# A change to a kernel

A Trainium2 kernel in raw Bass. Each change is traced through the code before it is run; then its result is given, and at the end why.

## The inputs

From the reference program:

~~~python
D_MODEL = 2048
BATCH = 1
SEQ = 256
DEPTH = 1
DEC_BATCH = 8
DEC_SEQ = 4
PAST_LEN = 256
PAGE_SIZE = 128
MIX_WIDTH = D_MODEL
A_WIDTH = MIX_WIDTH // 2
HEAD_DIM = 128
A_HEADS = A_WIDTH // HEAD_DIM
A_KV_HEADS = 2
IDX_HEADS = 16
IDX_DIM = 64
TOPK_MAX = 256
ATT_BLOCK = 128
NUM_BUCKETS = 32
MAX_DISTANCE = 128
B_WIDTH = MIX_WIDTH // 4
B_HEADS = 4
B_DV = B_WIDTH // B_HEADS
B_DK = B_DV // 2
GATE_RANK = 16
GATE_TEMP = 16.0
GLA_CHUNK = 64
C_WIDTH = MIX_WIDTH - A_WIDTH - B_WIDTH
C_GROUPS = 4
C_GROUP_DIM = C_WIDTH // C_GROUPS
GMLP_CHUNK = 128
FF_DIM = ((8 * D_MODEL // 3 + 255) // 256) * 256
PLE_DIM = 256
EPS = 1e-6
PROJ_SIZES = (A_HEADS * HEAD_DIM, A_KV_HEADS * HEAD_DIM, A_KV_HEADS * HEAD_DIM,
              IDX_HEADS * IDX_DIM, IDX_DIM, IDX_HEADS,
              B_HEADS * B_DK, B_HEADS * B_DK, B_WIDTH, GATE_RANK, B_WIDTH,
              C_WIDTH, C_WIDTH)
PROJ_TOTAL = sum(PROJ_SIZES)
kernel_name = "hybrid_dsa_gla_gmlp_decode_step"
~~~

The reference program's inputs, by name, type and shape:

~~~text
x_prompt: float32 [1, 256, 2048]
x_sample: float32 [8, 4, 2048]
cache_k: float32 [1, 20, 128, 2, 128]
cache_v: float32 [1, 20, 128, 2, 128]
cache_idx_k: float32 [1, 20, 128, 64]
state_gla: float32 [1, 8, 4, 64, 128]
page_table: int32 [8, 2]
p_prompt: float32 [1, 1, 256, 256]
p_sample: float32 [1, 8, 4, 256]
g_mix: float32 [1, 2048]
w_in: float32 [1, 2048, 5216]
q_norm_g: float32 [1, 128]
k_norm_g: float32 [1, 128]
rel_bias: float32 [32, 8]
w_gate_b: float32 [1, 16, 256]
b_gate_b: float32 [1, 256]
g_out_b: float32 [1, 128]
g_v_c: float32 [1, 512]
w_spatial: float32 [1, 4, 128, 128]
b_spatial: float32 [1, 4, 128]
w_out: float32 [1, 2048, 2048]
g_ffn: float32 [1, 2048]
w_ffn_gate: float32 [1, 2048, 5632]
w_ffn_up: float32 [1, 2048, 5632]
w_ffn_down: float32 [1, 5632, 2048]
g_ple: float32 [1, 2048]
w_ple_gate: float32 [1, 2048, 2048]
w_ple_proj: float32 [1, 256, 2048]
~~~

## The kernel

This version passes the check below. Parts that the changes do not touch are left out, as marked.

~~~python
from contextlib import ExitStack, contextmanager
import numpy as np
import concourse.bass as bass
from concourse import mybir
F32 = mybir.dt.float32
F32R = mybir.dt.float32r
I32 = mybir.dt.int32
U32 = mybir.dt.uint32
ALU = mybir.AluOpType
ACT = mybir.ActivationFunctionType
AX = mybir.AxisListType
P = 128
D = 2048
KT = D // P
SEQ, NB, NS = 256, 8, 4
TS = NB * NS
T = SEQ + TS
HD, NH, NG = 128, 8, 2
# ... lines 19 to 23 left out
BH, BDK, BDV, RANK = 4, 64, 128, 16
FF, PLE = 5632, 256
EPS = 1e-6
GATE_TEMP = 16.0
NBUCKET, MAXDIST = 32, 128
ROW_Q, ROW_RB, ROW_UC, ROW_K, ROW_V, ROW_KI, ROW_KD, ROW_QI = 0, 8, 12, 16, 18, 20, 21, 22
ROW_QB, ROW_KB, ROW_VB, ROW_VC = 30, 32, 34, 38
# ... lines 31 to 37 left out
N_OUT = D // P
# ... lines 39 to 42 left out
NSLOT = 4
GK = KT + PLE // P
NEG, MARK, TOP, BIG = -3.0e38, float(np.float32(-3.39e38)), 3.0e38, 1.0e30
DMAX = PAST + NS - 1
NDIST = 388
# ... lines 48 to 103 left out
    71: [("vn_nat", 0)],
    72: [("spatial", 0)],
    73: [("past", 0)],
    74: [("gate_rows", 0), ("outputs", 0)],
    76: [("out_norm", 0), ("gelu_u", 0)],
    77: [("state_s", 0)],
    78: [("gelu_u", 1)],
    79: [("state_s", 1), ("first_rows", 0)],
    80: [("gelu_u", 2)],
# ... lines 113 to 119 stand in the diff
        out[name] = (rows, at, cols)
        at += cols
    return out, at
def constants():
    where, total = const_columns()
    c = np.zeros((P, total), np.float32)
    def put(name, a):
        rows, at, cols = where[name]
        c[:rows, at:at + cols] = np.asarray(a, np.float32).reshape(rows, cols)
    p = np.arange(P)
    put("ident", np.eye(P))
    s, t = p[:, None], p[None, :]
    put("lev", np.stack([(s // (2 * L) == t // (2 * L)) & (s % (2 * L) < L) & (t % (2 * L) >= L)
                         for L in LEVELS], 1))
    put("tril", s <= t)
    b, i = np.arange(TS) // NS, np.arange(TS) % NS
    same = b[:, None] == b[None, :]
    put("wsm", (s // NS == t // NS) & (s <= t))
    scan = np.ones((P, T))
    scan[:, 0] = 0
    scan[:, SEQ::NS] = 0
    put("scan", scan)
    z, e, j, tq = p // 64, p % 64 // 32, p % 32 // NS, p % NS
    put("e16", p[:, None] == (2 * j + e)[None, :])
    put("wbm", ((b[None, None, :] == 2 * np.arange(NB // 2)[None, :, None] + z[:, None, None])
                & (i[None, None, :] == tq[:, None, None])) * (ID ** -0.5 * IH ** -0.5))
    adm = same & (i[None, :] <= i[:, None])
    put("adm", np.tile(adm, (4, 1)))
    put("admneg", np.tile(np.where(adm, 0.0, NEG), (4, 1)))
    rb, rt, rh = np.arange(P) // 32, np.arange(P) % 32 // NH, np.arange(P) % NH
    pb, pi, own = p % TS // NS, p % NS, p // TS == p % TS // (2 * NS)
    put("ex", np.stack([own[:, None] & (pb[:, None] == (4 * x + rb)[None, :]) & (pi[:, None] == rt[None, :])
                        for x in range(2)], 1) * BIG)
    put("eb", (p[:, None] < 2 * TS) & (p[:, None] % TS == (rt * NH + rh)[None, :]))
    put("blk", (p % TS // NS)[:, None] == np.arange(NB)[None, :])
    dist = np.maximum(DMAX - np.arange(NDIST), 0)
    half = NBUCKET // 2
# ... lines 157 to 163 stand in the diff
        self.eng, self.sem, self.n = eng, sem, 0
    def __call__(self, ins):
        self.n += 1
        ins.then_inc(self.sem, 1)
        self.eng.wait_ge(self.sem, self.n)
    @contextmanager
    def each(self, i, count, per):
        base, k = self.n, [0]
        def link(ins):
            k[0] += 1
            ins.then_inc(self.sem, 1)
            self.eng.wait_ge(self.sem, i * per + (base + k[0]))
        yield link
        assert k[0] == per, (k[0], per)
        self.n = base + per * count
def build_layer(nc, a, o):
    es = ExitStack()
    with es:
        def sb(name, shape, dt=F32, ctx=es):
            return ctx.enter_context(nc.sbuf_tensor(name, shape, dt))
        sems = {}
        def S(name):
            if name not in sems:
                sems[name] = es.enter_context(nc.semaphore(name))
            return sems[name]
        RW = 9 * P
        raw = sb("w_raw", [P, NSLOT, RW])
        whi = sb("w_hi", [P, NSLOT, RW], F32R)
        wlo = sb("w_lo", [P, NSLOT, RW], F32R)
# ... lines 193 to 195 left out
        gains = sb("gains", [P, 3, KT])
# ... lines 197 to 199 left out
        sq_hi = sb("sq_hi", [P, 2 * T], F32R, ctx=sq_ctx)
        sq_lo = sb("sq_lo", [P, 2 * T], F32R, ctx=sq_ctx)
# ... lines 202 to 205 left out
        tmp1, tmp2, tmp3 = tmp[:, 0, :], tmp[:, 1, :], tmp[:, 2, :]
        epsc = sb("epsc", [P, 1])
        epsw = sb("epsw", [P, 1])
        x_hi = sb("x_hi", [P, KT, T], F32R)
        x_lo = sb("x_lo", [P, KT, T], F32R)
# ... lines 211 to 214 left out
        proj = sb("proj", [P, N_ROWS, T], ctx=proj_ctx)
        def beneath(name, shape):
            with ExitStack() as own:
                return sb(name, shape, F32R, ctx=own)
        choice_r = beneath("choice_r", [P, 3 * P])
        where, n_const = const_columns()
        consts = sb("consts", [P, n_const], ctx=proj_ctx)
        C = {n: consts[0:r, at:at + cols] for n, (r, at, cols) in where.items()}
        bias_p = sb("bias_p", [P, NH, SEQ], ctx=proj_ctx)
        bias_r = beneath("bias_r", [P, T])
        bias_s = sb("bias_s", [P, T], ctx=proj_ctx)
        bias_n = sb("bias_n", [2 * TS, NS], ctx=proj_ctx)
        vnat = sb("vnat", [P, 3, NG * HD], ctx=proj_ctx)
        wi_n = sb("wi_n", [P, 2, IH], ctx=proj_ctx)
        sc = sb("sc", [P, 2, SEQ], ctx=proj_ctx)
        top8 = sb("top8", [P, 8], ctx=proj_ctx)
        chosen_s = beneath("chosen_s", [P, T])
        sc_s = sb("sc_s", [P, T + 7], ctx=proj_ctx)
        top8s = sb("top8s", [P, 8], ctx=proj_ctx)
        sm = sb("sm", [P, 20], ctx=proj_ctx)
        wgb = sb("wgb", [P, 256], ctx=proj_ctx)
        lg2 = sb("lg2", [P, 4, T], ctx=proj_ctx)
        la, lsp = lg2[:, 0:2, :], lg2[:, 2:4, :]
        bc = sb("bc", [P, 2, T], ctx=proj_ctx)
        dd = sb("dd", [P, 2, 2, T], ctx=proj_ctx)
        ebs = sb("ebs", [P, 2, TS], ctx=proj_ctx)
        qes = sb("qes", [P, 2, NB, 32], ctx=proj_ctx)
        att = sb("att", [P, 2, 4, P], ctx=proj_ctx)
        att_c = sb("att_c", [P, 2, 2, P], ctx=proj_ctx)
        att_s = sb("att_s", [P, BH * TS], ctx=proj_ctx)
        ix_ctx = ExitStack()
        rl = [sb(f"rl{tt}", [P, 4, P * (tt + 1)], ctx=ix_ctx) for tt in range(2)]
        rl_s = sb("rl_s", [P, NB // 2, T], ctx=ix_ctx)
# ... lines 248 to 254 stand in the diff
        soft_s = sb("soft_s", [P, T + 3 * P], ctx=proj_ctx)
        proj_ctx.close()
        x_f = proj[:, 0:KT, :]
        SQ = ROW_QI + 3
        qk = proj[:, ROW_QI:ROW_QI + 8, :].rearrange("p (z n r) t -> p z n r t", z=2, n=2)
        qe, ke = qk[:, 0], qk[:, 1]
        kdm = proj[:, ROW_QI:ROW_QI + 2, :].rearrange("p a t -> p (a t)")[:, 0:NB * BDK]\
            .rearrange("p (b n) -> p b n", b=NB)
        prob, pt = soft[:, 0:NR * SEQ], soft[:, NR * SEQ:2 * NR * SEQ]
# ... lines 264 to 270 left out
        def rows(first, last):
            return proj[:, first:last, :].rearrange("p a t -> p (a t)")
# ... lines 273 to 275 left out
        s0 = [rows(r, r + 4)[:, 0:8 * BDV].rearrange("p (b r v) -> p b r v", b=4, r=2) for r in (ROW_K, ROW_VC)]
# ... lines 277 to 287 left out
        n_hi = sb("n_hi", [P, KT, T], F32R)
        h = sb("h", [P, KT, T])
        n_lo = sb("n_lo", [P, KT, T], F32R)
# ... lines 291 to 294 left out
        out_hi = [m0_hi[:, k, :] if k < M0 else m_hi[:, k, :] for k in range(KT)]
        out_lo = [m0_lo[:, k, :] if k < M0 else m_lo[:, k, :] for k in range(KT)]
        p_hi = m_hi[:, 2:4, :]
        p_lo = m_lo[:, 0:2, :]
        acc = es.enter_context(nc.psum_tensor("acc", [P, 2, 512], F32))
        px = es.enter_context(nc.psum_tensor("px", [P, 6, 512], F32))
        table = nc.dram_tensor("bias_table", [NH, NCOPY, NDIST], F32, kind="Internal").ap()
        halves = (KT // 2, KT // 2)
        phases = [("in", N_IN, halves, a["w_in"], 0), ("out", N_OUT, halves, a["w_out"], 0)]
        for hf in range(HALVES):
            phases += [(f"up{hf}", 2 * FH, halves, a["w_gu"], hf * 2 * FH),
                       (f"down{hf}", N_OUT, (6, 5, 6, 5), a["w_down"], hf * 2 * N_OUT)]
        phases += [("ple", N_OUT, (GK // 2, GK // 2), a["w_ple"], 0)]
        stream, tile0, g0, n_tiles = {}, {}, 0, 0
        for name, n, parts, src, first in phases:
            stream[name] = (g0, n, parts, src, first)
            tile0[name] = n_tiles
            g0 += n * len(parts)
            n_tiles += n
        following = {x[0]: y[0] for x, y in zip(phases, phases[1:])}
        loaded = [S(f"w_loaded{s}") for s in range(NSLOT)]
        def chunk(name, i, c):
            g0, n, parts, src, first = stream[name]
            per, in_row = 2 * len(parts), min(len(parts), 2)
            if isinstance(i, int) and i * per + c >= n * len(parts):
                return chunk(following[name], 0, i * per + c - n * len(parts))
            part = c % len(parts)
            row, k0 = i * (per // in_row) + (first + c // in_row), sum(parts[:part])
            if name == "in":
                row = SOURCE[row]
            return i * per + (g0 + c), (g0 + c) % NSLOT, row, k0, parts[part], i * (per // NSLOT) + (g0 + c) // NSLOT, src
        def exists(name, i, c):
            g0, n, parts, src, first = stream[name]
            return name in following or not isinstance(i, int) or i * 2 * len(parts) + c < n * len(parts)
        def load_chunk(sp, name, i, c):
            G, slot, row, k0, kt, nth, src = chunk(name, i, c)
            at = k0 % (src.shape[2] // P)
            merged = src is a["w_in"] and row == MISC_TILE
            if not isinstance(G, int) or G >= NSLOT:
                sp.wait_ge(S("w_lo_done"), G - (NSLOT - 1))
            if merged:
                dst = raw[:, slot, 0:kt * P].rearrange("p (k n) -> p k n", n=P)
                low, high = [src[r, :, at * P:(at + kt) * P].rearrange("p (k n) -> p k n", n=P) for r in (MISC_TILE, KI_TILE)]
                sp.dma_start(dst[:, :, 0:ID], low[:, :, 0:ID]).then_inc(S(f"misc_loaded{slot}"), 16)
                sp.dma_start(dst[:, :, ID:P], high[:, :, ID:P]).then_inc(loaded[slot], 16)
                return
            sp.dma_start(raw[:, slot, 0:kt * P], src[bass.ds(row, 1), :, at * P:(at + kt) * P].rearrange("o p n -> (o p) n"))\
                .then_inc(loaded[slot], 16)
        def load_phase(sp, name):
            g0, n, parts, src, first = stream[name]
            with sp.Fori(0, n // 2) as i:
                for c in range(2 * len(parts)):
                    load_chunk(sp, name, i, c)
        def split_hi(act, name, i, c):
# ... lines 349 to 352 left out
            if not isinstance(G, int) or G >= NSLOT:
                act.wait_ge(S("w_used"), G - (NSLOT - 1))
# ... lines 355 to 367 left out
        def tile_done(name, i, j):
            g0, n, parts, src, first = stream[name]
            return i * (2 * len(parts)) + (g0 + (j + 1) * len(parts))
        def paced_round(eng, name, split, evict, i):
            n_parts = len(stream[name][2])
            for j in range(2):
                for q in range(n_parts):
                    if q == n_parts - 1:
                        evict(i, j)
                    if exists(name, i, j * n_parts + q + NSLOT):
                        split(eng, name, i, j * n_parts + q + NSLOT)
        def paced(eng, name, split, evict, start=0):
            rounds_ = stream[name][1] // 2
            with eng.Fori(start, rounds_ - 1) as i:
                paced_round(eng, name, split, evict, i)
            paced_round(eng, name, split, evict, rounds_ - 1)
        def row_of(ap, k):
            return ap[k] if isinstance(ap, list) else ap[:, k, :]
        def products(out, slot, k0, kt, m_hi_, m_lo_, first=True, last=True, at=0):
            for k in range(kt):
                w_h = whi[:, slot, (at + k) * P:(at + k + 1) * P]
                w_l = wlo[:, slot, (at + k) * P:(at + k + 1) * P]
                nc.tensor.matmul(out, w_h, row_of(m_hi_, k0 + k), start=first and k == 0, stop=False)
                nc.tensor.matmul(out, w_h, row_of(m_lo_, k0 + k), start=False, stop=False)
                ins = nc.tensor.matmul(out, w_l, row_of(m_hi_, k0 + k), start=False, stop=last and k == kt - 1)
            return ins
# ... lines 394 to 399 left out
        def do(stages, half):
            for stage, arg in TIMETABLE.get(half, ()):
                if stage in stages:
                    stages[stage](arg)
        def norm_sums(n):
            bank = 0 if n < 5 else 2
            return px[:, bank:bank + 2, :].rearrange("p b t -> p (b t)")
        levels = [P] + LEVELS
        def index_bank(tt):
# ... lines 409 to 414 stand in the diff
        def blocks(ap, n):
            L, w = levels[n], (T if levels[n] <= NS // 2 else SEQ)
            v = ap[:, :, 0:w].rearrange("p r (b l) -> p r b l", l=2 * L)
            return v[:, :, :, 0:L], v[:, :, :, L:2 * L], w // (2 * L), L
        @block.sync
        def _(sp):
            for k0, k1, parts in BEGIN:
                sp.dma_start(x_f[:, k0:k1, :], a["xT"][:, k0:k1, :]).then_inc(S(f"x_loaded{k0}"), 16)
                for t, c in parts:
                    sp.dma_start(quarter(raw, t, c), a["w_in"][SOURCE[t], :, 4 * c * P:4 * (c + 1) * P])\
                        .then_inc(loaded[2 * (c // 2) + t] if c % 2 else S(f"w_quarter{t}{c}"), 16)
            sp.dma_start(small[:, 0:9], a["small"]).then_inc(S("small_loaded"), 16)
# ... lines 427 to 433 stand in the diff
                load_chunk(sp, "in", c // NSLOT, c % NSLOT)
                if c == 3 * NSLOT + 1:
                    sp.wait_ge(S("acc_read"), kept(ROW_KI))
                    sp.dma_start(proj[0:ID, ROW_KD, :], proj[ID:P, ROW_KI, :]).then_inc(S("ki_copied"), 16)
            load_phase(sp, "out")
            for hf in range(HALVES):
                load_phase(sp, f"up{hf}")
                if hf == 0:
                    sp.dma_start(p_f[:, :, :], a["pT"]).then_inc(S("p_loaded"), 16)
                load_phase(sp, f"down{hf}")
            load_phase(sp, "ple")
            for m0, m1 in ((0, 8), (8, 12), (12, 14), (14, 15)):
                sp.wait_ge(S("y_ready"), m1)
                sp.dma_start(o["yT"][:, m0:m1, :], h[:, m0:m1, :]).then_inc(S("y_stored"), 16)
            for c, done, n in ((0, S("y_first"), 1), (T // 2, S("y_ready"), N_OUT)):
                sp.wait_ge(done, n)
                sp.dma_start(o["yT"][:, N_OUT - 1, c:c + T // 2], h[:, N_OUT - 1, c:c + T // 2]).then_inc(S("y_stored"), 16)
            sp.wait_ge(S("y_stored"), 16 * 6)
        @block.gpsimd
        def _(pool):
            link = Steps(pool, S("pool_step"))
            nc.gpsimd.memset(epsc[:, :], EPS)
            nc.gpsimd.memset(ones[:, :], 1.0).then_inc(S("ones_ready"), 1)
# ... lines 457 to 462 stand in the diff
            nc.gpsimd.dma_start(pages[:, :], a["pages"]).then_inc(S("pages_loaded"), 16)
            pool.wait_ge(S("pages_loaded"), 16)
            def page(b, n):
                return pool.value_load(pages[0:1, b * NPG + n:b * NPG + n + 1], min_val=0, max_val=NPOOL - 1)
            pool.wait_ge(S("x_ready"), KT)
            pool.wait_ge(S("x_sq"), 2)
            for b in range(NB):
                for n in range(NPG):
                    src = a["cache_ik"][bass.ds(page(b, n), 1), :, :].rearrange("o p n -> (o p) n")
                    pool.dma_start(ki_s[:, b, n * PAGE:(n + 1) * PAGE], src).then_inc(S("ki_pages"), 16)
            def read_bias(dst, first, rows_, keys):
                src = bass.AP(tensor=table.tensor, offset=first, ap=[[NDIST - 1, rows_], [NCOPY * NDIST, NH], [1, keys]])
# ... lines 475 to 497 left out
            pool.wait_ge(S("att_zero"), 1)
# ... lines 499 to 514 left out
            two, low = slice(0, 2 * TS), slice(TS, 2 * TS)
            link(nc.gpsimd.tensor_copy(bias_s[two, PAST:T].rearrange("p (b i) -> p b i", b=NB),
                                       bias_n[:, :].unsqueeze(1).broadcast_to([2 * TS, NB, NS])))
            link(nc.gpsimd.tensor_copy(prob_s[two, :].bitcast(F32R), bias_s[two, :]))
            link(nc.gpsimd.tensor_tensor(bias_r[low, :], bias_s[low, :], prob_s[low, :], ALU.subtract))
            link(nc.gpsimd.tensor_copy(bias_r[0:TS, :], bias_s[0:TS, :]))
# ... lines 521 to 540 left out
            nc.gpsimd.tensor_tensor(ws, ws, C["tril"].unsqueeze(1).broadcast_to([P, 4, P]), ALU.mult)
            nc.gpsimd.tensor_tensor(wss, wss, C["wsm"], ALU.mult)\
# ... lines 543 to 547 left out
            pool.dma_start(s0[0], a["state"][:, 0:4, :, :]).then_inc(S("s0_loaded"), 16)
# ... lines 549 to 552 left out
            pool.dma_start(s0[1], a["state"][:, 4:8, :, :]).then_inc(S("s0_loaded"), 16)
            pool.wait_ge(S("kdn_ready"), 1)
            pool.wait_ge(S("level_s_read"), 1)
            nc.gpsimd.tensor_tensor(kdm, kdn_s.unsqueeze(1).broadcast_to([P, NB, BDK]),
                                    C["blk"].unsqueeze(2).broadcast_to([P, NB, BDK]), ALU.mult).then_inc(S("kdm_ready"), 1)
# ... lines 558 to 560 left out
            pool.dma_start(o["gla_s"][:, 0:4, :, :], s0[0]).then_inc(S("state_stored"), 16)
# ... lines 562 to 567 left out
            pool.dma_start(o["gla_s"][:, 4:8, :, :], s0[1]).then_inc(S("state_stored"), 16)
            for nth, name in enumerate(["out", f"down{HALVES - 1}"]):
                pool.wait_ge(S("ms_mm"), nth + 1)
                link(nc.gpsimd.memset(ssq[:, :], 0.0))
                with pool.Fori(0, KT) as m, link.each(m, KT, 1) as lk:
# ... lines 573 to 576 left out
                    pool.wait_ge(S("ssq_added"), m + (nth * KT + 1))
        @block.scalar
        def _(act):
            link = Steps(act, S("act_step"))
# ... lines 581 to 585 left out
            def keep_raw(t):
                act.wait_ge(S("w_used"), 6 if t == 2 else 3 + t)
# ... lines 588 to 592 left out
            for k0, k1, parts in BEGIN:
# ... lines 594 to 596 left out
                for t, c in parts:
                    act.wait_ge(loaded[2 * (c // 2) + t] if c % 2 else S(f"w_quarter{t}{c}"), 16)
                    done, _ = quarter_hi(t, c)
                    A(quarter(whi, t, c), quarter(raw, t, c), ACT.Copy).then_inc(done, 4 if (t, c) == (1, 3) else 1)
# ... lines 601 to 612 left out
            act.wait_ge(S("consts_loaded"), 32)
# ... lines 614 to 616 left out
            def bias_out(_):
                act.wait_ge(S("btab_ready"), 1)
                act.dma_start(table, btab[:, :].unsqueeze(1).broadcast_to([NH, NCOPY, NDIST])).then_inc(S("table_written"), 16)
            def index(q):
                act.wait_ge(S("idx_mm"), q + 1)
                for tt in range(2):
                    if q:
                        act.wait_ge(S("rl_free"), 2 * q - 1 + tt)
                    bank = index_bank(tt)
# ... lines 626 to 763 left out
            act.wait_ge(S("w_used"), 2 * N_IN)
# ... lines 765 to 780 left out
            for hf in range(HALVES):
                def gate(i, j):
                    if j == 0:
                        act.wait_ge(S("acc_read"), i * 2 + (tile0[f"up{hf}"] + 1))
                        nc.scalar.activation(tmp2, tmp1, ACT.Silu).then_inc(S("gate_ready"), 1)
# ... lines 786 to 790 left out
            nc.scalar.activation(p_hi, p_f[:, :, :], ACT.Copy).then_inc(S("p_hi_ready"), 1)
            def sigmoid(i, j):
                act.wait_ge(S("acc_read"), i * 2 + (tile0["ple"] + j + 1))
                nc.scalar.activation(tmp2, tmp1, ACT.Sigmoid).then_inc(S("ple_gate"), 1)
# ... lines 795 to 797 left out
        def _(dve):
            link = Steps(dve, S("dve_step"))
            V = nc.vector
            for k0, k1, parts in BEGIN:
                for k in range(k0, k1):
                    dve.wait_ge(S("x_hi_ready"), k + 1)
                    V.scalar_tensor_tensor(x_lo[:, k, :], x_f[:, k, :], gains[:, 0, k:k + 1],
                                           x_hi[:, k, :].bitcast(F32), ALU.mult, ALU.subtract).then_inc(S("x_ready"), 1)
                for t, c in parts:
                    dve.wait_ge(*quarter_hi(t, c))
                    done, _ = quarter_lo(t, c)
                    V.tensor_tensor(quarter(wlo, t, c), quarter(raw, t, c), quarter(whi, t, c).bitcast(F32), ALU.subtract)\
                        .then_inc(done, 1)
# ... lines 811 to 815 left out
            def keep(t):
                dve.wait_ge(S("w_used"), 2 * t + 2)
                V.tensor_tensor(proj[:, ORDER[t], :], acc[:, (t + 1) % 2, 0:T], rstd[:, :], ALU.mult).then_inc(S("acc_read"), 1)
# ... lines 819 to 840 left out
            def weights(_):
# ... lines 842 to 844 left out
                V.tensor_tensor(wb[:, :, :], px[:, 3, 64:64 + TS].unsqueeze(1).broadcast_to([P, NB // 2, TS]),
                                C["wbm"].rearrange("p (b t) -> p b t", b=NB // 2), ALU.mult).then_inc(S("weights_done"), 1)
# ... lines 847 to 855 left out
            def bias_table(_):
                dve.wait_ge(S("btab_mm"), 1)
                V.tensor_copy(btab[:, :], px[0:NH, 2, 0:NDIST]).then_inc(S("btab_ready"), 1)
# ... lines 859 to 892 left out
            def pick_s(arg):
                r0, r1 = arg
                if r0 == 0:
                    dve.wait_ge(S("att_zero"), 1)
# ... lines 897 to 943 left out
            def scale_q(_):
                V.tensor_scalar(qb, qb, BDK ** -0.5, None, ALU.mult).then_inc(S("qb_scaled"), 1)
# ... lines 946 to 952 left out
            def level(v):
                dve.wait_ge(S("level_mm"), v + 1)
                if v == 0:
                    dve.wait_ge(S("att_zero"), 1)
                for m in VISITS[v]:
                    bank = level_bank(m)
# ... lines 959 to 961 left out
                    else:
                        mask = C["ident"] if m == 0 else C["lev"][:, (m - 2) * P:(m - 1) * P]
                        V.copy_predicated(att[:, :, :, :], mask.bitcast(U32).unsqueeze(1).unsqueeze(1).broadcast_to([P, 2, 4, P]),
                                          px[:, bank:bank + 2, :].rearrange("p e (a t) -> p e a t", a=4)).then_inc(S("level_read"), 1)
                        dve.wait_ge(S("level_read"), m + 1)
                for m in (() if v == 4 else (2 * v, 2 * v + 1)):
# ... lines 968 to 971 left out
                    V.tensor_tensor(blocks(ke[:, m % 2], m)[0], k1, e1, ALU.mult).then_inc(S("level_ready"), 1)
# ... lines 973 to 989 left out
            def decayed(_):
                dve.wait_ge(S("e_last"), 1)
                link(V.memset(qes[:, :, :, :], 0.0))
                for e in range(2):
                    pp = slice(64 * e, 64 * e + 64)
                    V.tensor_tensor(qes[pp, :, :, NS * e:NS * e + NS], by_seq(proj[pp, ROW_QB:ROW_QB + 2, SEQ:T]), by_seq(ebs[pp, :, :]),
                                    ALU.mult)
                V.tensor_tensor(kdT, kb, dd[:, 1, :, :], ALU.mult).then_inc(S("kd_ready"), 1)
# ... lines 998 to 1009 left out
            def softmax_s(x):
# ... lines 1011 to 1014 left out
                V.tensor_scalar(prob_s, prob_s, sm[:, 18:19], None, ALU.mult).then_inc(S("p_s_ready"), 1)
# ... lines 1016 to 1039 left out
            def state_s(half):
                dve.wait_ge(S("ss_mm"), half + 1)
                dve.wait_ge(S("s0_decayed"), 1)
                bank = 0 if half else 4
                new = px[:, bank:bank + 2, :].rearrange("p r (b v) -> p b r v", b=4)
                V.tensor_tensor(s0[half], s0[half], new, ALU.add)\
# ... lines 1046 to 1056 left out
            def gelu_u(r):
                dve.wait_ge(S("gelu_ready"), r + 1)
                V.tensor_tensor(proj[:, ROW_UC + r, :], gsum[:, r, :], proj[:, ROW_UC + r, :], ALU.mult)\
# ... lines 1060 to 1065 left out
            for half in range(FIRST_STAGE, 2 * N_IN):
# ... lines 1067 to 1069 left out
                if half < 2 * N_IN - 1:
                    split_lo(dve, "in", 0, half + NSLOT)
            for c in range(1, len(M_PARTS)):
                cs = slice(*M_PARTS[c])
# ... lines 1074 to 1076 left out
                if c == 1:
                    split_lo(dve, "in", 0, 2 * N_IN - 1 + NSLOT)
# ... lines 1079 to 1081 left out
            def tile_into_h(m, bank, chunks, tile, gain, lk):
                dve.wait_ge(S("w_used"), chunks)
                hm = one(h, m)
                V.tensor_tensor(hm, hm, acc[:, bank, 0:T], ALU.add).then_inc(S("acc_read"), 1)
# ... lines 1086 to 1088 left out
                lk(V.tensor_scalar(tmp1, hm, gains[:, gain, bass.ds(m, 1)], None, ALU.mult))
# ... lines 1090 to 1092 left out
            def rounds(name, evict_tile, per):
                n_rounds = stream[name][1] // 2
                with dve.Fori(0, n_rounds - 1) as i, link.each(i, n_rounds - 1, per) as lk:
                    paced_round(dve, name, split_lo, lambda i, j: evict_tile(i, j, lk), i)
                paced_round(dve, name, split_lo, lambda i, j: evict_tile(i, j, link), n_rounds - 1)
            t0 = tile0["out"]
            def into_h(i, j, lk):
                dve.wait_ge(S("h_loaded"), 32)
                dve.wait_ge(S("state_stored"), 16 * 3)
                tile_into_h(i * 2 + j, j, tile_done("out", i, j), i * 2 + (t0 + j + 1), 1, lk)
            rounds("out", into_h, 4)
            for hf in range(HALVES):
                ut = tile0[f"up{hf}"]
                def hidden(i, j, lk):
                    dve.wait_ge(S("w_used"), tile_done(f"up{hf}", i, j))
                    dve.wait_ge(S("root_ready"), 2)
                    if j == 0:
                        V.tensor_tensor(tmp1, acc[:, 0, 0:T], rstd[:, :], ALU.mult).then_inc(S("acc_read"), 1)
                        return
                    V.tensor_tensor(tmp3, acc[:, 1, 0:T], rstd[:, :], ALU.mult).then_inc(S("acc_read"), 1)
                    dve.wait_ge(S("acc_read"), i * 2 + (ut + 2))
                    dve.wait_ge(S("gate_ready"), i + (hf * FH + 1))
                    lk(V.tensor_tensor(tmp3, tmp3, tmp2, ALU.mult))
                    lk(V.tensor_copy(one(a_hi, i), tmp3))
                    V.tensor_tensor(one(a_lo, i), tmp3, one(a_hi, i).bitcast(F32), ALU.subtract)\
                        .then_inc(S("a_ready"), 1)
                    dve.wait_ge(S("a_ready"), i + (hf * FH + 1))
                rounds(f"up{hf}", hidden, 2)
                dt, gain, name = tile0[f"down{hf}"], 2 if hf == HALVES - 1 else None, f"down{hf}"
                def more_h(i, j, lk):
                    tile_into_h(i * 2 + j, j, tile_done(name, i, j), i * 2 + (dt + j + 1), gain, lk)
                rounds(name, more_h, 0 if gain is None else 4)
            dve.wait_ge(S("p_hi_ready"), 1)
            V.tensor_tensor(p_lo, p_f[:, :, :], p_hi.bitcast(F32), ALU.subtract).then_inc(S("p_ready2"), 1)
            def ple(i, j, lk):
                dve.wait_ge(S("gate_mm"), i * 2 + (j + 1))
# ... lines 1129 to 1142 stand in the diff
            rounds("ple", ple, 2)
        @block.tensor
        def _(pe):
            M = nc.tensor.matmul
            tr = nc.tensor.transpose
            ident = C["ident"]
            def group(name, i, j, out, hi_, lo_, ready=lambda k: None, after=lambda q: None, between=None):
                n_parts = len(stream[name][2])
                for q in range(n_parts):
# ... lines 1152 to 1154 left out
                    at = 0
                    if between and q == 0:
                        at = kt // 2
                        products(out, slot, k0, at, hi_, lo_, last=False)
                        between()
                    products(out, slot, k0 + at, kt - at, hi_, lo_, first=q == 0 and not at, last=q == n_parts - 1, at=at)\
                        .then_inc(S("w_used"), 1)
                    after(q)
            def tile_free(name, i, per, j):
                if isinstance(i, int) and tile0[name] + per * i + j < 2:
                    return
                pe.wait_ge(S("acc_read"), i * per + (tile0[name] + j - 1))
            def mean_squares(n):
                M(px[:, 5, 0:T], ones[:, :], ssq[:, :], start=True, stop=True).then_inc(S("ms_mm"), 1)
            firsts = [(0, 0, 0, 2), (0, 0, 2, 4), (1, 0, 0, 4)] + [(t, c, 4 * c, 4 * c + 4) for c in range(1, 4) for t in range(2)]
            for t, c, k0, k1 in firsts:
                out, w_h, w_l = px[:, t, 0:T], quarter(whi, t, c), quarter(wlo, t, c)
                pe.wait_ge(*quarter_hi(t, c))
                for k in range(k0, k1):
                    pe.wait_ge(S("x_hi_ready"), k + 1)
                    M(out, w_h[:, k % 4 * P:k % 4 * P + P], x_hi[:, k, :], start=k == 0, stop=False)
                for k in range(k0, k1):
                    pe.wait_ge(S("x_ready"), k + 1)
                    M(out, w_h[:, k % 4 * P:k % 4 * P + P], x_lo[:, k, :], start=False, stop=False)
                pe.wait_ge(*quarter_lo(t, c))
                for k in range(k0, k1):
                    ins = M(out, w_l[:, k % 4 * P:k % 4 * P + P], x_hi[:, k, :], start=False, stop=k == KT - 1)
                if c % 2:
                    ins.then_inc(S("w_used"), 1)
# ... lines 1184 to 1189 left out
            def weights(_):
                pe.wait_ge(S("acc_read"), kept(ROW_KI))
                pe.wait_ge(S("consts_loaded"), 32)
                for tt in range(2):
                    M(px[:, 3, IH * tt:IH * tt + IH], proj[:, ROW_KI, P * tt:P * tt + P], ident[:, 0:IH], start=True, stop=True)
                M(px[:, 3, 64:64 + TS], C["e16"], proj[:, ROW_KI, SEQ:T], start=True, stop=True)\
                    .then_inc(S("weights_mm"), 1)
            def bias_table(_):
                M(px[0:NH, 2, 0:NDIST], relb[:, :], C["bucket"], start=True, stop=True).then_inc(S("btab_mm"), 1)
            def index(q):
# ... lines 1200 to 1203 left out
                for tt in range(2):
                    nk, bank = P * (tt + 1), index_bank(tt)
                    for jj in range(2):
                        for e in range(2):
                            pp = slice(64 * e, 64 * e + 64)
                            ins = M(px[:, bank + e, 256 * jj:256 * jj + nk],
                                    proj[pp, ROW_QI + 2 * q + jj, P * tt:P * tt + P], proj[pp, ROW_KI if e else ROW_KD, 0:nk],
                                    start=True, stop=True)
                ins.then_inc(S("idx_mm"), 1)
            def index_end(_):
                pe.wait_ge(S("relu_s_done"), 1)
                pe.wait_ge(S("btab_ready"), 1)
                for pair in range(NB // 2):
                    ins = M(px[TS * pair:TS * pair + TS, 2, 0:T], wb[:, pair, :], rl_s[:, pair, :], start=True, stop=True)
                ins.then_inc(S("idx_s_acc"), 1)
            def index_s(_):
# ... lines 1220 to 1222 left out
                for b in range(NB):
                    for e in range(2):
                        at = 64 * (b % 2) + 32 * e
                        ins = M(px[at:at + 32, 2 + b // 2, 0:T], qi_s[64 * e:64 * e + 64, b, :], ki_s[64 * e:64 * e + 64, b, :],
                                start=True, stop=True)
                ins.then_inc(S("idx_s_mm"), 1)
            def norm(n):
# ... lines 1230 to 1236 left out
                for c0, c1 in ((0, 512), (512, 2 * T)):
                    M(sums[:, c0:c1], ones_r[:, :], sq_hi[:, c0:c1], start=True, stop=False)
                    ins = M(sums[:, c0:c1], ones_r[:, :], sq_lo[:, c0:c1], start=False, stop=True)
# ... lines 1240 to 1248 left out
            def softmax(u):
# ... lines 1250 to 1256 left out
                for r0 in range(0, NR, per):
                    bank = px[:, 2 + r0 * nk // 512, :]
                    for r in range(per):
                        ins = M(bank[:, r * nk:(r + 1) * nk], proj[:, NR * g + r0 + r, P * tt:P * tt + P],
# ... lines 1261 to 1272 left out
            def mix(u):
                tt, g = UNITS[u]
                pe.wait_ge(S("pt_ready"), u + 1)
                for s in range(tt + 1):
                    ins = M(px[:, 2, :], vnat[:, s, g * HD:(g + 1) * HD], pt[:, NR * P * s:NR * P * (s + 1)],
                            start=s == 0, stop=s == tt)
                ins.then_inc(S("mix_mm"), 1)
            def gate(_):
                pe.wait_ge(S("wgb_loaded"), 16)
                pe.wait_ge(S("norm_root"), 1)
                for r in range(2):
                    ins = M(px[:, r, 0:T], wgb[:, r * P:(r + 1) * P], proj[:, ROW_KI, :], start=True, stop=True)
# ... lines 1285 to 1289 left out
            def level(v):
# ... lines 1291 to 1293 left out
                if v == 1:
                    pe.wait_ge(S("pt_ready"), 4)
                    pe.wait_ge(S("pt_s_ready"), 2)
                if v == 3:
                    pe.wait_ge(S("vbn_ready"), 1)
                if v == 0:
                    pe.wait_ge(S("mix_s_out"), 1)
                    pe.wait_ge(S("exp_s_ready"), 2)
                    pe.wait_ge(S("qb_scaled"), 1)
                    pe.wait_ge(S("acc_read"), kept(ROW_KB + 1))
# ... lines 1304 to 1315 stand in the diff
                for n, m in enumerate((0, 7, 8)):
                    q_, k_ = pairs(m)
                    for r in range(2):
                        for e in range(2):
                            pp, at = slice(64 * e, 64 * e + 64), TS * (2 * r + e)
                            ins = M(px[at:at + TS, e, TS * n:TS * n + TS], k_[pp, r, SEQ:T], q_[pp, r, SEQ:T],
                                    start=True, stop=True)
                ins.then_inc(S("level_s_mm"), 1)
            def vn_nat(_):
# ... lines 1325 to 1329 left out
                for g in range(4):
                    ins = M(px[TS * g:TS * g + TS, 4, 0:P], proj[:, ROW_VC + g, SEQ:T], ident, start=True, stop=True)
                ins.then_inc(S("vn_mm"), 1)
            def vb_nat(_):
# ... lines 1334 to 1340 left out
                for q in range(BH):
                    ins = M(px[TS * q:TS * q + TS, 4, 0:BDV], proj[:, ROW_VB + q, SEQ:T], ident, start=True, stop=True)
                ins.then_inc(S("vb_mm"), 1)
            def softmax_s(x):
# ... lines 1345 to 1352 left out
                M(out, ex_r[:, P * x:P * x + P], chosen_s[:, :], start=True, stop=False)
                M(out, eb_r, bias_r[:, :], start=False, stop=False)
                for b4 in range(4):
                    for g in range(NG):
                        ins = M(out[32 * b4:32 * b4 + 32, :], qpad[:, 4 * x + b4, g, :], k_s[x][:, b4, g, :],
# ... lines 1358 to 1365 left out
            def mix_s(x):
                pe.wait_ge(S("pt_s_ready"), x + 1)
                pe.wait_ge(S("v_pages"), 16 * 4 * NPG * (x + 1))
                for s, w in enumerate(widths):
                    for b4 in range(4):
                        at = P * s + 32 * b4
                        ins = M(px[32 * b4:32 * b4 + 32, 3 * x, 0:NG * HD], pt_s[:, at:at + 32],
# ... lines 1373 to 1379 left out
            def kd_nat(_):
# ... lines 1381 to 1385 left out
                for hd in range(BH):
                    own = ident[:, BDK * (hd % 2):BDK * (hd % 2) + BDK]
                    ins = M(px[TS * hd:TS * hd + TS, 0, 0:BDK], kdT[:, hd // 2, SEQ:T], own, start=True, stop=True)
                ins.then_inc(S("kd_mm"), 1)
            def outputs(_):
                pe.wait_ge(S("gsum_ready"), 1)
                pe.wait_ge(S("past_ready"), 1)
                for r in range(2):
                    for e in range(2):
                        hd = 2 * r + e
                        vs = slice(BDV * hd, BDV * hd + BDV)
                        M(px[:, hd, 0:P], vbn[:, 0, vs], att[:, e, r, :], start=True, stop=True)
                        M(px[:, hd, P:SEQ], vbn[:, 0, vs], att_c[:, e, r, :], start=True, stop=False)
                        M(px[:, hd, P:SEQ], vbn[:, 1, vs], att[:, e, 2 + r, :], start=False, stop=True)
# ... lines 1400 to 1426 left out
            def out_norm(_):
                pe.wait_ge(S("osq_ready"), 1)
                for q in range(BH):
                    ins = M(px[:, q, 0:T], ones[:, :], osq[:, q, :], start=True, stop=True)
                ins.then_inc(S("o_ssq"), 1)
            def state_s(half):
                pe.wait_ge(S("kdm_ready"), 1)
                pe.wait_ge(S("o_root") if half else S("state_p_ready"), 1)
                bank = 0 if half else 4
                for b in range(4):
                    for r in range(2):
                        for e in range(2):
                            own = slice(TS * (2 * r + e), TS * (2 * r + e) + TS)
                            ins = M(px[64 * e:64 * e + 64, bank + r, BDV * b:BDV * b + BDV], kdm[own, 4 * half + b, :], vbn_s[own, :],
                                    start=True, stop=True)
                ins.then_inc(S("ss_mm"), 1)
            def spatial(_):
# ... lines 1444 to 1447 left out
                for g in range(4):
                    cs = slice(P * g, P * g + P)
                    for tt in range(2):
                        M(px[:, g, P * tt:P * tt + P], vnn[:, tt, cs], ws[:, g, :], start=True, stop=True)
                M(px[:, 5, 0:4 * TS], vnn_s, wss, start=True, stop=True).then_inc(S("sp_gm"), 1)
# ... lines 1453 to 1457 left out
            for t in range(NSLOT, N_IN):
                if t == NSLOT:
# ... lines 1460 to 1462 left out
                group("in", t // 2, t % 2, acc[:, (t + 1) % 2, 0:T], x_hi, x_lo, after=lambda q: do(stages, 2 * t + q),
                      between=squares_sum if t == NSLOT else None)
            for c, (a0, a1) in enumerate(M_PARTS):
                pe.wait_ge(S("m_ready"), c + 1)
                for j in range(2):
# ... lines 1468 to 1470 left out
                    ins = products(acc[:, j, 0:T], (2 * N_IN + 2 * j + a0 // 8) % NSLOT, a0, a1 - a0, out_hi, out_lo, first=c == 0, last=a1 == KT,
                                   at=a0 % 8)
                    if (a1, j) in ((8, 0), (16, 1)):
                        ins.then_inc(S("w_used"), 1)
                    if (a1, j) == (16, 0):
                        ins.then_inc(S("w_used"), 2)
            with pe.Fori(1, N_OUT // 2) as i:
# ... lines 1478 to 1480 left out
            def behind_norm(name, n, hi_, lo_):
                g0, _, parts, *_ = stream[name]
                tile_free(name, 0, 2, 0)
                pe.wait_ge(S("w_lo_done"), g0 + 1)
                pe.wait_ge(S("n_ready"), n * KT - 1)
                products(acc[:, 0, 0:T], g0 % NSLOT, 0, parts[0], hi_, lo_, last=False).then_inc(S("w_used"), 1)
                pe.wait_ge(S("w_lo_done"), g0 + 2)
                rest = KT - parts[0]
                products(acc[:, 0, 0:T], (g0 + 1) % NSLOT, parts[0], rest - 1, hi_, lo_, first=False, last=False)
                pe.wait_ge(S("n_ready"), n * KT)
                ins = products(acc[:, 0, 0:T], (g0 + 1) % NSLOT, KT - 1, 1, hi_, lo_, first=False, at=rest - 1)
                ins.then_inc(S("w_used") if name != "ple" else S("gate_mm"), 1)
                pe.wait_ge(S("ssq_added"), n * KT)
                mean_squares(n)
            for hf in range(HALVES):
# ... lines 1496 to 1499 left out
                with pe.Fori(1 if hf == 0 else 0, FH) as i:
                    for j in range(2):
                        tile_free(f"up{hf}", i, 2, j)
                        group(f"up{hf}", i, j, acc[:, j, 0:T], n_hi, n_lo)
                def hidden_ready(k):
                    pe.wait_ge(S("a_ready"), FH * hf + k)
                for j in range(2):
                    tile_free(f"down{hf}", 0, 2, j)
                    group(f"down{hf}", 0, j, acc[:, j, 0:T], a_hi, a_lo, ready=hidden_ready)
                with pe.Fori(1, N_OUT // 2) as i:
                    for j in range(2):
# ... lines 1511 to 1535 stand in the diff
    k, m = w.shape
    return np.ascontiguousarray(w.reshape(kt, P, m // P, P).transpose(2, 1, 0, 3).reshape(m // P, P, kt * P))
def kernel(**inputs):
    import concourse.bacc as bacc
    from concourse.bass_utils import run_bass_kernel_spmd
    x = {k: np.asarray(v) for k, v in inputs.items()}
    def featT(p, s, n):
        both = np.concatenate([p.reshape(SEQ, n * P), s.reshape(TS, n * P)])
        return np.ascontiguousarray(both.T.reshape(n, P, T).transpose(1, 0, 2))
    w = x["w_in"][0]
    edges = np.cumsum([0, NH * HD, NG * HD, NG * HD, IH * ID, ID, IH, BH * BDK, BH * BDK, BH * BDV, RANK,
                       BH * BDV, 4 * P, 4 * P])
    q, k, v, qi, ki, wi, qb, kb, vb, gb, rb, uc, vc = [w[:, s:e] for s, e in zip(edges, edges[1:])]
    misc = np.zeros((D, P), w.dtype)
    misc[:, 0:IH] = wi
    misc[:, GB0:GB0 + RANK] = gb
    w_in = np.concatenate([qi, ki, ki, misc, q, k, v, qb, kb, vb, vc, rb, uc], axis=1)
    gate, up = tiles(x["w_ffn_gate"][0], KT), tiles(x["w_ffn_up"][0], KT)
    down = x["w_ffn_down"][0].reshape(HALVES, 2, DK, P, N_OUT, P).transpose(0, 4, 1, 3, 2, 5)
    small = np.concatenate([x["q_norm_g"][0][:, None], x["k_norm_g"][0][:, None], x["g_out_b"][0][:, None],
                            x["b_gate_b"][0].reshape(2, P).T, x["g_v_c"][0].reshape(4, P).T], axis=1)
    w_sp = x["w_spatial"][0].transpose(2, 0, 1)
    arrays = {
        "xT": featT(x["x_prompt"], x["x_sample"], KT),
        "pT": featT(x["p_prompt"], x["p_sample"], PLE // P),
        "gains": np.stack([x[g][0].reshape(KT, P).T for g in ("g_mix", "g_ffn", "g_ple")], axis=1),
        "small": small,
        "pages": x["page_table"].reshape(1, NB * NPG).astype(np.int32),
        "w_in": tiles(w_in, KT),
        "w_out": tiles(x["w_out"][0], KT),
        "w_gu": np.stack([gate, up], axis=1).reshape(2 * FT, P, KT * P),
        "w_down": down.reshape(HALVES * N_OUT * 2, P, DK * P),
        "w_ple": np.concatenate([tiles(x["w_ple_gate"][0], KT), tiles(x["w_ple_proj"][0], PLE // P)], axis=2),
        "cache_k": x["cache_k"][0].transpose(0, 3, 2, 1),
        "cache_v": x["cache_v"][0].reshape(NPOOL, PAGE, NG * HD),
        "cache_ik": np.tile(x["cache_idx_k"][0].transpose(0, 2, 1), (1, 2, 1)),
        "state": x["state_gla"][0].reshape(NB, 2, 2, BDK, BDV).transpose(2, 3, 0, 1, 4).reshape(P, NB, 2, BDV),
        "rel_bias": x["rel_bias"],
        "w_gate_b": x["w_gate_b"][0],
        "w_sp": w_sp,
        "w_sps": np.tile(w_sp[0:NS, :, 0:NS], (NB, 1, NB)),
# ... lines 1577 to 1579 left out
    arrays = {k_: np.ascontiguousarray(v_) for k_, v_ in arrays.items()}
# ... lines 1581 to 1586 left out
    y, kv, kiT, gp, gs, vn = [np.asarray(r.results[0][f"out_{n}"]) for n in SHAPES]
# ... lines 1588 to 1598 left out
~~~

## The check

Each version is built for the chip and then run in the instruction-level simulator with its race detector on. The run must end, and the outputs must be finite and agree with the reference within bounds. A version can fail by a data race, a semaphore race, a deadlock, NaN or inf, wrong values, a read of memory that it has not written, or a refusal by the build. The simulator fills memory that was never written with NaN and refuses most reads of bytes that still belong to an earlier tile.

## Change 1, to the kernel above

~~~diff
--- before.py
+++ after.py
@@ -113,7 +113,7 @@
 }
 CONST = {"ex": (P, 2 * P), "eb": (P, P), "ident": (P, P), "lev": (P, 7 * P), "tril": (P, P), "wsm": (P, P),
          "scan": (P, T), "e16": (P, P), "wbm": (P, NB // 2 * TS), "adm": (P, TS), "admneg": (P, TS),
-         "blk": (P, NB), "bucket": (NBUCKET, NDIST)}
+         "blk": (P, NB), "bucket": (P, NDIST)}
 def const_columns():
     at, out = 0, {}
     for name, (rows, cols) in CONST.items():
@@ -157,7 +157,7 @@
     large = half + (np.log(np.maximum(dist, 1).astype(np.float32) / half)
                     / np.float32(np.log(MAXDIST / half)) * (NBUCKET - half)).astype(np.int32)
     bucket = np.where(dist < half, dist, np.minimum(large, NBUCKET - 1))
-    put("bucket", np.arange(NBUCKET)[:, None] == bucket[None, :])
+    put("bucket", p[:, None] == bucket[None, :])
     return c
 class Steps:
     def __init__(self, eng, sem):
@@ -248,7 +248,7 @@
         wb = sb("wb", [P, NB // 2, TS], ctx=ix_ctx)
         qi_s = sb("qi_s", [P, NB, 32], ctx=ix_ctx)
         btab = sb("btab", [NH, NDIST], ctx=ix_ctx)
-        relb = sb("relb", [NBUCKET, NH], ctx=ix_ctx)
+        relb = sb("relb", [P, NH], ctx=ix_ctx)
         ix_ctx.close()
         soft = sb("soft", [P, 2 * NR * SEQ + NB * NG * 32], ctx=proj_ctx)
         sp_o = sb("sp_o", [P, 2, BDV], ctx=proj_ctx)
@@ -409,6 +409,7 @@
             return 0 if tt else 4
         def level_bank(m):
             return 4 if m and m % 2 == 0 else 0
+        PARTS = {1: [(0, P, 0)], 2: [(0, 64, 64)], 3: [(0, 64, 0), (64, P, 64)]}
         VISITS = [(0,), (1, 2), (3, 4), (5, 6), (7, 8)]
         def by_seq(ap):
             return ap.rearrange("p r (b i) -> p r b i", i=NS)
@@ -427,7 +428,8 @@
             for c in range(NSLOT):
                 load_chunk(sp, "in", 1, c)
             sp.dma_start(consts[:, :], a["consts"]).then_inc(S("consts_loaded"), 16)
-            sp.dma_start(relb[:, :], a["rel_bias"]).then_inc(S("consts_loaded"), 16)
+            sp.wait_ge(S("att_zero"), 1)
+            sp.dma_start(relb[0:NBUCKET, :], a["rel_bias"]).then_inc(S("consts_loaded"), 16)
             sp.wait_ge(S("att_zero"), 1)
             sp.dma_start(wgb[GB0:GB0 + RANK, :], a["w_gate_b"]).then_inc(S("wgb_loaded"), 16)
             for c in range(2 * NSLOT, 2 * N_IN):
@@ -457,6 +459,7 @@
             nc.gpsimd.memset(att[:, :, :, :], 0.0)
             nc.gpsimd.memset(att_s[:, :], 0.0)
             nc.gpsimd.memset(wgb[:, :], 0.0)
+            nc.gpsimd.memset(relb[:, :], 0.0)
             nc.gpsimd.memset(vnat[:, 2, :], 0.0)
             nc.gpsimd.memset(bias_s[:, :], 0.0)
             nc.gpsimd.memset(sc_s[:, T:T + 7], TOP).then_inc(S("att_zero"), 1)
@@ -1129,14 +1132,15 @@
                 dve.wait_ge(S("root_ready"), 3)
                 V.tensor_tensor(tmp1, acc[:, j, 0:T], rstd[:, :], ALU.mult).then_inc(S("acc_read"), 1)
                 dve.wait_ge(S("ple_gate"), i * 2 + (j + 1))
-                dve.wait_ge(S("w_used"), tile_done("ple", i, j))
                 hm = one(h, i * 2 + j)
                 if isinstance(i, int) and (i, j) == (N_OUT // 2 - 1, 1):
                     half = T // 2
-                    for c, done in ((0, S("y_first")), (half, S("y_ready"))):
+                    for c, done, mm, count in ((0, S("y_first"), S("first_mm"), 1), (half, S("y_ready"), S("w_used"), tile_done("ple", i, j))):
+                        dve.wait_ge(mm, count)
                         link(V.tensor_tensor(tmp3[:, c:c + half], tmp2[:, c:c + half], px[:, j, c:c + half], ALU.mult))
                         V.tensor_tensor(hm[:, c:c + half], hm[:, c:c + half], tmp3[:, c:c + half], ALU.add).then_inc(done, 1)
                     return
+                dve.wait_ge(S("w_used"), tile_done("ple", i, j))
                 lk(V.tensor_tensor(tmp3, tmp2, px[:, j, 0:T], ALU.mult))
                 V.tensor_tensor(hm, hm, tmp3, ALU.add).then_inc(S("y_ready"), 1)
                 dve.wait_ge(S("y_ready"), i * 2 + (j + 1))
@@ -1304,12 +1308,13 @@
                 for m in VISITS[v]:
                     (q_, k_), bank = pairs(m), level_bank(m)
                     for tt in range(1 if m == 1 else 2):
-                        tq = 1 if m == 1 else tt
                         for r in range(2):
-                            for e in range(2):
-                                pp = slice(64 * e, 64 * e + 64)
-                                ins = M(px[:, bank + e, 256 * tt + P * r:256 * tt + P * r + P], k_[pp, r, P * tt:P * tt + P],
-                                        q_[pp, r, P * tq:P * tq + P], start=True, stop=True)
+                            for s0, s1, t0 in PARTS[min(m, 3) if m else 3]:
+                                for e in range(2):
+                                    pp, first, tq = slice(64 * e, 64 * e + 64), P * tt, P * (1 if m == 1 else tt)
+                                    at = 256 * tt + P * r + t0
+                                    ins = M(px[s0:s1, bank + e, at:at + s1 - s0], k_[pp, r, first + s0:first + s1],
+                                            q_[pp, r, tq + t0:tq + t0 + s1 - s0], start=True, stop=True)
                 ins.then_inc(S("level_mm"), 1)
             def level_s(_):
                 pe.wait_ge(S("level_read"), 9)
@@ -1511,25 +1516,34 @@
                         tile_free(f"down{hf}", i, 2, j)
                         group(f"down{hf}", i, j, acc[:, j, 0:T], a_hi, a_lo)
             g0, _, parts, *_ = stream["ple"]
-            def ple(i, j):
+            def ple(i, j, at_end=False):
                 tile_free("ple", i, 2, j)
                 pe.wait_ge(S("w_lo_done"), i * 4 + (g0 + 2 * j + 1))
                 products(acc[:, j, 0:T], (g0 + 2 * j) % NSLOT, 0, parts[0], n_hi, n_lo, last=False).then_inc(S("w_used"), 1)
                 pe.wait_ge(S("w_lo_done"), i * 4 + (g0 + 2 * j + 2))
                 products(acc[:, j, 0:T], (g0 + 2 * j + 1) % NSLOT, parts[0], KT - parts[0], n_hi, n_lo, first=False)\
                     .then_inc(S("gate_mm"), 1)
-                if not isinstance(i, int):
+                if not isinstance(i, int) or i:
                     pe.wait_ge(S("y_ready"), i * 2 + (j - 1))
-                inputs(j)
+                if at_end:
+                    last_inputs()
+                else:
+                    inputs(j)
             def inputs(j):
                 products(px[:, j, 0:T], (g0 + 2 * j + 1) % NSLOT, 0, GK - KT, p_hi, p_lo, at=KT - parts[0]).then_inc(S("w_used"), 1)
+            def last_inputs():
+                for c0, c1, done in ((0, T // 2, S("first_mm")), (T // 2, T, S("w_used"))):
+                    products(px[:, 1, c0:c1], (g0 + 3) % NSLOT, 0, GK - KT, p_hi[:, :, c0:c1], p_lo[:, :, c0:c1], at=KT - parts[0])\
+                        .then_inc(done, 1)
             behind_norm("ple", 2, n_hi, n_lo)
             pe.wait_ge(S("p_ready2"), 1)
             inputs(0)
             ple(0, 1)
-            with pe.Fori(1, N_OUT // 2) as i:
+            with pe.Fori(1, N_OUT // 2 - 1) as i:
                 for j in range(2):
                     ple(i, j)
+            for j in range(2):
+                ple(N_OUT // 2 - 1, j, at_end=j == 1)
 SHAPES = {"yT": (P, KT, T), "kvT": (P, 4, T), "kiT": (ID, T), "gla_p": (P, 2, BDV), "gla_s": (P, NB, 2, BDV),
           "vn_s": (P, 4, TS)}
 def tiles(w, kt):
~~~

### Trace

1. Hunks in order.
 - `bucket` goes from (NBUCKET, NDIST) to (P, NDIST), and its `put` now compares `p[:, None]`.
 - `relb` goes from [32, NH] to [128, NH].
 - `PARTS` is new, a table of (s0, s1, t0).
 - On SP, a wait on `att_zero` comes before the DMA into `relb[0:NBUCKET, :]`.
 - On Pool, `memset(relb)` is added before the `att_zero` increment.
 - In the DVE `ple`, the `w_used` wait moves. The last tile waits on `first_mm` for columns 0:144 and on `w_used` for 144:288, reading `px[:, 1]`.
 - In the PE `level`, the matmuls are cut into PARTS over banks 0/1 or 4/5.
 - In the PE `ple`, round 7 is peeled, the `y_ready` wait is widened to integer i > 0, and `last_inputs` writes bank 1 of `px` in two halves.

2. Bucket shapes. `put` does `c[:rows, ...] = a.reshape(rows, cols)`, with rows = 128 and a = [128, 388]. Bucket values are at most 31, so rows 32 to 127 are zero. Column totals do not change, since `const_columns` counts columns only. `relb` still takes 8*4 = 32 bytes per partition, so no address moves.

3. Are `relb` rows 32:128 written before PE reads them? `nc.gpsimd.memset(relb[:, :], 0.0)` precedes the memset that carries `.then_inc(S("att_zero"), 1)` on the same engine. Each Q7 core takes its share of the instructions in order, and an instruction completes only when all eight cores are done, so the increment covers the relb memset. SP then waits `att_zero >= 1` and loads rows 0:32, incrementing `consts_loaded`. PE waits for 32, the full total of both DMAs. `relb.T @ bucket` adds 96 zero products. Order and values hold.

4. Can the new SP wait block? Pool reaches `att_zero` through plain memsets, before its pages DMA, and the printed lines there contain no wait. SP had the same wait one line later anyway. No cycle appears.

5. Level products, indices. `levels = [P] + LEVELS`, and the mask for m is lev block m-2.
 - m = 0: the key is 3, giving blocks (0:64, 0:64) and (64:128, 64:128). The mask is ident, and the diagonal lies inside them.
 - m = 1: the part is (0, 128, 0), tt = 0, first = 0, tq = 128, at = 128r, width 128. These are the operands used before.
 - m = 2, L = 64: the mask needs s < 64 and t >= 64. The part (0, 64, 64) writes `px[0:64, 4+e, 256tt+128r+64 : +64]` from k columns 128tt..+64 and q columns 128tt+64..+64. This matches.
 - m = 8, L = 1: the mask lies within pairs, so inside the 64-blocks.
 Every selected element is written.

6. `copy_predicated` still reads all of `px[:, bank:bank+2, :]`. Do the unselected bytes hold NaN? For m = 0, banks 0 and 1 were filled by the index products with tt = 1: bank 0+e, columns 0:256 and 256:512, all 128 partitions. For m = 2, banks 4 and 5 had columns 0:128 and 256:384 from index tt = 0 and 0:288 from `index_s`. Columns 384:512 need another writer. Visit v == 1, the first level to use bank 4, waits `pt_ready >= 4`. That suggests the softmax transposes (4 heads x 256 keys = 1024 columns, two whole banks) sit in banks 4 and 5, but those lines are left out. On that reading the stale bytes are finite and the mask discards them. This remains a modest doubt.

7. Tile legality of the parts. K = 64 starts at partition 64e and the output starts at partition 0 or 64; both are legal tile positions. Row tile e always writes bank+e, so two row tiles never share a bank, which the Trainium skill's PSUM page warns about. Each part starts and stops its own group, so clearing bits does no harm. The loop names `s0` and `t0` are local to PE's `level`, so the outer `s0` list used by the state code is not rebound.

8. PE `ple` counts.
 - First: `ple(0, 1)` has i = 0, so there is no y_ready wait. `inputs(0)` used bank 0 and this tile uses bank 1.
 - Middle: i = 3, j = 0 waits `y_ready >= 5`, meaning tile 4, the previous user of bank 0, has been read.
 - Last: i = 7 waits 13 for j = 0 and 14 for j = 1. DVE has issued tiles 12 and 13 by then, so these are reachable.
 `w_lo_done` is 28 + g0 + 2j + 1, as in the loop. `w_used` still gets two increments for tile 15: one after the first part and one from the second half of `last_inputs`. SP's and ACT's counts are unaffected.

9. DVE counts. The Fori covers rounds 0 to 6, each with two `lk` calls; the final round uses `link`. `first_mm` is incremented once and waited for 1. `w_used` is waited at `tile_done("ple", 7, 1)`, the last increment. All are reachable, and the tmp3 halves are disjoint.

10. Does the second half's `start=True` damage the first half? It clears the has_written bits of the whole bank, not its data, and the first half's six matmuls were issued earlier and complete in order. The values survive. `p_hi[:, :, 0:144]` passed to `row_of` gives [P, 144], matching the output width.

11. What separates the DVE read of the first half from the PE writes of the second? PE issues six matmuls into `px[:, 1, 0:144]`, the last incrementing `first_mm`, and then immediately six into `px[:, 1, 144:288]` with no wait between. DVE does `dve.wait_ge(S("first_mm"), 1)` and then reads `px[:, j, c:c + half]` with j = 1, c = 0. The byte ranges differ, but one PSUM bank is 512 fp32 columns, so both lie in bank 1 and on all four quadrants.

12. Could another wait close it? DVE also waits `ple_gate >= 16`. That comes from ACT after `acc_read`, itself after `gate_mm`, which PE increments before `last_inputs` begins. It therefore says nothing about the second half. The old line `dve.wait_ge(S("w_used"), tile_done("ple", i, j))` ahead of both halves was the separation, and it now guards only c = 144. The PSUM page says a TensorE write and a VectorE read in one bank and quadrant collide even at disjoint columns, and asks for guarding by bank and quadrant. Nothing orders this pair.

13. Weighing. Constants, relb, level blocks, counts and the peeled round hold, apart from the unseen writer of columns 384:512. The unordered pair in bank 1 at the last tile is present on every schedule as a missing order. Whether it is reported depends on the check working by bank rather than by bytes. The forecast is a PSUM bank conflict between PE's second half and DVE's first-half read; a pass is the main alternative.

Verdict before the run: it fails with a data race (chance of passing: 40 in 100).

### Result

The version failed with a data race.

~~~text
PsumBankConflict: PSUM bank conflict (core 0): DVE READ(px) and the earlier PE WRITE(px) both use PSUM bank 3, partitions 0-31, and nothing orders them: the earlier instruction is PE instruction #10392 and engine DVE is only synchronized with PE instructions through #10386.
Prior Instruction I-8102 :  PE Matmult out=[dt.float32@px_set+656:[[3072, 128], [1, 144]]] in=[dt.float32r@x_hi_set+1008:[[4608, 128], [1, 144]], dt.float32r@w_lo_set+2176:[[4608, 128], [1, 128]]] start_tensor_calc=False stop_tensor_calc=True tile_size=(128, 128) tile_position=(0, 0)  update:S[w_used]++1
Current Instruction I-3735 : DVE TensorTensor wait:S[first_mm]>=1 out=[dt.float32@tmp_set+576:[[864, 128], [1, 144]]] in=[dt.float32@tmp_set+288:[[864, 128], [1, 144]], dt.float32@px_set+512:[[3072, 128], [1, 144]]] op=AluOpType.mult  update:S[dve_step]++1
~~~

## Trying a fix

Steps 11 and 12 found it. `acc` fills banks 0 and 1, so bank 3 is `px[:, 1]`. PE #10392, writing at `px_set+656` (512 + 144), is the second half's last matmul; DVE reads `px_set+512` and knows PE only through #10386, six matmuls earlier.

~~~diff
--- before.py
+++ after.py
@@ -1136,7 +1136,8 @@
                 if isinstance(i, int) and (i, j) == (N_OUT // 2 - 1, 1):
                     half = T // 2
-                    for c, done, mm, count in ((0, S("y_first"), S("first_mm"), 1), (half, S("y_ready"), S("w_used"), tile_done("ple", i, j))):
+                    for c, bank, done, mm, count in ((0, 1, S("y_first"), S("first_mm"), 1),
+                                                     (half, 5, S("y_ready"), S("w_used"), tile_done("ple", i, j))):
                         dve.wait_ge(mm, count)
-                        link(V.tensor_tensor(tmp3[:, c:c + half], tmp2[:, c:c + half], px[:, j, c:c + half], ALU.mult))
+                        link(V.tensor_tensor(tmp3[:, c:c + half], tmp2[:, c:c + half], px[:, bank, c:c + half], ALU.mult))
                         V.tensor_tensor(hm[:, c:c + half], hm[:, c:c + half], tmp3[:, c:c + half], ALU.add).then_inc(done, 1)
                     return
@@ -1533,6 +1534,6 @@
                 products(px[:, j, 0:T], (g0 + 2 * j + 1) % NSLOT, 0, GK - KT, p_hi, p_lo, at=KT - parts[0]).then_inc(S("w_used"), 1)
             def last_inputs():
-                for c0, c1, done in ((0, T // 2, S("first_mm")), (T // 2, T, S("w_used"))):
-                    products(px[:, 1, c0:c1], (g0 + 3) % NSLOT, 0, GK - KT, p_hi[:, :, c0:c1], p_lo[:, :, c0:c1], at=KT - parts[0])\
+                for bank, c0, c1, done in ((1, 0, T // 2, S("first_mm")), (5, T // 2, T, S("w_used"))):
+                    products(px[:, bank, c0:c1], (g0 + 3) % NSLOT, 0, GK - KT, p_hi[:, :, c0:c1], p_lo[:, :, c0:c1], at=KT - parts[0])\
                         .then_inc(done, 1)
             behind_norm("ple", 2, n_hi, n_lo)
~~~

The second half now goes to `px[:, 5]`, so the DVE read of `px[:, 1]` meets no later PE write. The last `mean_squares` result there is likely read before `root_ready` reaches 3; DVE then raises `acc_read`, which PE awaits in `tile_free`. Semaphore counts and allocations stay unchanged. The remaining risk is a hidden fault, chiefly the unseen writer of level columns 384:512, which seems smaller because the run got past the levels. Chance of passing: 88 in 100.

The patched version passed the check.

The run confirms that nothing unordered remains between the `px` reads and writes, that the counts hold and that the values agree; the patched version was not run on a chip. The patch cures the fault and adds no wait: the overlap and the change stay, at the price of using columns 144:288 of `px[:, 5]` as well. That its last reader has finished rested on left-out lines, as the forecast's "likely" says. No run tested the other hunks alone.

## Why change 1 failed

The deciding rule is in the PSUM page of the Trainium skill: a bank and quadrant must be guarded as a whole. That page measures error 1004 and wrong reads for such overlaps, disjoint columns included, so a chip is at risk whenever the two overlap in time; not run there. Before the change, the `w_used` wait stood ahead of both reads, so no PE write to that bank was outstanding.

The trace in hindsight. Steps 11 and 12 decided it, and both hold. Step 6 leaned on left-out lines for columns 384:512 of banks 4 and 5. The patched version keeps the level parts and passes, so the simulator reported no unwritten read there, though the writer stays unseen. Step 13's doubt, whether the check goes by bank or by bytes, is settled: by bank and by partitions. The patched version also keeps the `relb` load and the peeled round, which supports steps 3, 4, 8 and 9 for the simulator only.

To carry over. When one PSUM result is split so that a reader starts on the first part while TensorE writes the rest, check that the parts lie in different banks (or quadrants), because disjoint columns of one bank do not separate the engines.
